# A change to a kernel

A Trainium2 kernel in Tile. Each change is traced through the code before it is run; then its result is given, and at the end why.

## The inputs

From the reference program:

~~~python
D_MODEL = 1024
BATCH = 1
SEQ = 1024
DEPTH = 1
DEC_BATCH = 8
DEC_SEQ = 8
PAST_LEN = 8192
PAGE_SIZE = 128
MIX_WIDTH = D_MODEL
A_GROUPS = 4
A_WIDTH = MIX_WIDTH // 2
A_CH = A_WIDTH // A_GROUPS
CHUNK = 128
R_HEADS = 4
R_WIDTH = MIX_WIDTH - A_WIDTH
R_DK = R_WIDTH // R_HEADS
R_DV = R_WIDTH // R_HEADS
RET_CHUNK = 128
ROPE_BASE = 10000.0
IN_WIDTH = 2 * A_WIDTH + 4 * R_WIDTH
N_MEM = 256
CA_HEADS = 4
CA_DH = D_MODEL // CA_HEADS
PEER_HEADS = 8
PEER_KEYS = 128
PEER_EXPERTS = PEER_KEYS * PEER_KEYS
PEER_TOPK = 16
PEER_DKEY = 256
PEER_DHALF = PEER_DKEY // 2
PEER_BLOCK = 128
ALPHA = (2 * DEPTH) ** 0.25
BETA = (8 * DEPTH) ** -0.25
LN_EPS = 1e-5
kernel_name = 'hybrid_gmlp_retention_peer_step'
_first_inputs = setup_inputs
_narrow_inputs = setup_inputs
~~~

The reference program's inputs, by name, type and shape:

~~~text
x_prompt: float32 [1, 1024, 1024]
x_sample: float32 [8, 8, 1024]
mem_prompt: float32 [1, 256, 1024]
cache_mem_k: float32 [1, 8, 256, 4, 256]
cache_mem_v: float32 [1, 8, 256, 4, 256]
state_ret: float32 [1, 8, 4, 128, 128]
w_in: float32 [1, 1024, 3072]
w_s: float32 [1, 4, 128, 128]
b_s: float32 [1, 4, 128]
gate_ln_g: float32 [1, 4, 128]
gate_ln_b: float32 [1, 4, 128]
ret_gn_g: float32 [1, 4, 128]
ret_gn_b: float32 [1, 4, 128]
w_o: float32 [1, 1024, 1024]
ln1_g: float32 [1, 1024]
ln1_b: float32 [1, 1024]
ca_wq: float32 [1, 1024, 1024]
ca_wk: float32 [1, 1024, 1024]
ca_wv: float32 [1, 1024, 1024]
ca_wo: float32 [1, 1024, 1024]
ln2_g: float32 [1, 1024]
ln2_b: float32 [1, 1024]
peer_wq: float32 [1, 1024, 2048]
peer_subkeys: float32 [1, 8, 2, 128, 128]
peer_u: float32 [1, 16384, 1024]
peer_v: float32 [1, 16384, 1024]
ln3_g: float32 [1, 1024]
ln3_b: float32 [1, 1024]
~~~

## The kernel

This version passes the check below. Parts that the changes do not touch are left out, as marked.

~~~python
from contextlib import ExitStack
import numpy as np
import concourse.bass as bass
import concourse.tile as tile
from concourse import mybir
from concourse._compat import with_exitstack
F32 = mybir.dt.float32
F32R = mybir.dt.float32r
I32 = mybir.dt.int32
U32 = mybir.dt.uint32
AF = mybir.ActivationFunctionType
ALU = mybir.AluOpType
AX = mybir.AxisListType
D = 1024
NT = 8
SMP = 8
KB = 8
GK = 2
ALPHA = 2.0 ** 0.25
EPS = 1e-5
GAM = [1.0 - 2.0 ** (-5.0 - h) for h in range(4)]
BATCHES = [[0, 1], [2, 3, 8], [4, 5], [6, 7]]
TLS = True
MS = ""
SC = 100
GOFF = 0
POFF = 0
DP = 0
JA = (1,1)
OJ = 2
WORD = (2,3,0,4,5,1)
GOK = (2,"w_in",0)
XB = 5
GS = (0,1)
NGB = 1
PL = 1
PD = (1,1)
DO = 15
EA = 1
EB = 1
EC = 1
KV = 1
XG = 1
QG = 0
SG = 0
GD = 3
OI = 4
G1 = 2
G3 = 1
G4 = 1
PQT = 2
PQ = 2
PS = 2
SPREAD = ((0,2,3,5),(0,1,3,4))
PIN = 1
PO = 0
PG = 0
PC = 0
PP = 0
NR = 10
NAT = 4
NA = 12
NG = 6
LAG = 3
NFL = 4
ND = 2
GT = [0,8,5,6,7]
DT = [1,2,3,4]
JORD = ("u0","v0","u8","u5 v8","u6 v5","u7 v6","v7")
FB = 2
COST_G = 1.4
COST_U = 1.9
NEG = -3.0e38
def rows(t):
    return 64 if t == SMP else 128
C_OFF = {}
def _consts():
    f = np.float32
# ... lines 79 to 81 left out
    def put(name, a):
        a = np.asarray(a, np.float64).astype(f)
        full = np.zeros((128, int(np.prod(a.shape[1:]))), f)
        full[: a.shape[0]] = a.reshape(a.shape[0], -1)
        C_OFF[name] = (off[0], full.shape[1])
        off[0] += full.shape[1]
        cols.append(full)
    put("ident", np.eye(128))
    inv = (f(1.0) / (f(10000.0) ** (np.arange(64, dtype=f) / f(64)))).astype(f)
# ... lines 91 to 97 left out
    ROT = np.ascontiguousarray(np.stack([cos, cos, sin, -sin], 2).reshape(9, 128, 256).astype(f))
# ... lines 99 to 107 left out
    put("iota", np.tile(np.arange(128.0)[None], (128, 1)))
    put("i16", np.tile(np.arange(16.0)[None], (128, 1)))
    return np.concatenate(cols, 1)
CONST = _consts()
class Weights:
    def __init__(self, tc, nc, pool, seq, src):
        self.tc = tc
        self.nc, self.pool, self.seq, self.src = nc, pool, seq, src
        self.tiles = {}
        self.loaded = 0
        self.done = 0
        self.load()
    def load(self):
        while self.loaded < len(self.seq) and self.loaded < self.done + NR:
            name, c, k = self.seq[self.loaded]
            w = self.pool.tile([128, 512], F32, name="wr", tag="wr", bufs=NR)
            self.nc.sync.dma_start(w, self.src[name][c, k])
            self.tiles[self.loaded] = w
            self.loaded += 1
    def mm(self, i, grp, p, lT, last):
        for k in range(grp * GK, (grp + 1) * GK):
            u = KB * i + k
            w = self.tiles[u]
            self.nc.tensor.matmul(p, lhsT=lT(k), rhs=w, start=k == 0, stop=k == KB - 1)
            del w
            if last:
                del self.tiles[u]
                self.done += 1
                self.load()
            if k % 2:
                yield 1.3
@with_exitstack
def body(ctx: ExitStack, tc: tile.TileContext, a):
    nc = tc.nc
    if MS:
        ctx.enter_context(tc.manual_schedule(engines={getattr(mybir.EngineType, e) for e in MS.split()}))
    pg = ctx.enter_context(tc.tile_pool(name="pg", bufs=1))
    pc = ctx.enter_context(tc.tile_pool(name="pc", bufs=1, space=bass.MemoryType.PSUM))
    dr = ctx.enter_context(tc.tile_pool(name="dr", bufs=1, space=bass.MemoryType.DRAM))
    fctx, qctx = ExitStack(), ExitStack()
    sb = fctx.enter_context(tc.tile_pool(name="sb", bufs=1))
    sq = qctx.enter_context(tc.tile_pool(name="sq", bufs=1, side="right"))
    pm = fctx.enter_context(tc.tile_pool(name="pm", bufs=1, space=bass.MemoryType.PSUM))
    ps = qctx.enter_context(tc.tile_pool(name="ps", bufs=1, space=bass.MemoryType.PSUM, side="right"))
    def T(shape, tag, bufs=1, dt=F32):
        return sb.tile(shape, dt, name=tag, tag=tag, bufs=bufs)
    def TQ(shape, tag, bufs=1, dt=F32):
        return sq.tile(shape, dt, name=tag, tag=tag, bufs=bufs)
    def TG(shape, tag, bufs=1, dt=F32):
        return pg.tile(shape, dt, name=tag, tag=tag, bufs=bufs)
    cnt = [0]
    def MX():
        return ps.tile([128, 512], F32, name="mx", tag="mx", bufs=1)
    def MM(bi):
        cnt[0] += 1
        if bi < XB and cnt[0] % 3 == 0:
            return MX()
        return pm.tile([128, 512], F32, name="mm", tag="mm", bufs=2)
    def SM():
        return ps.tile([128, 512], F32, name="sm", tag="sm", bufs=2)
    def bc(ap1d, n, P=128):
        return bass.AP(tensor=ap1d.tensor, offset=ap1d.offset, ap=[[0, P], [1, n]])
    cst = TG([128, CONST.shape[1]], "cst")
    nc.scalar.dma_start(cst, a["const"])
    def C(name, P=128):
        o, n = C_OFF[name]
        return cst[:P, o:o + n]
    ident = C("ident")
    i16 = C("i16")
    iota = C("iota")
    gsc = dr.tile([32, 128, 128, 16], F32, name="gsc")
    x2Td = {t: dr.tile([128, 8, 128], F32, name=f"x2T{t}") for t in DT}
    mkd = [dr.tile([128, 4, 256], F32, name=f"mkd{c}") for c in range(2)]
    mvd = [dr.tile([2, 128, 512], F32, name=f"mvd{c}") for c in range(2)]
# ... lines 182 to 184 left out
    seq = []
    plan = []
    for bi in range(len(BATCHES) + 1):
        pq = [(bi - 1, "pq", c) for c in range(4)] if bi else []
        if bi < len(BATCHES):
            names = ("w_in",) * 6 + (() if bi else ("wk",) * 2 + ("wv",) * 2) + ("w_o",) * 2 + ("wq",) * 2 + ("wo",) * 2
            for j, name in enumerate(names):
                plan.append((bi, name, j if j < 6 else j % 2))
                for c in range(4):
                    if pq and SPREAD[bi == 1][c] == j:
                        plan.append(pq[c])
        else:
            plan += pq
    for _, name, c in plan:
        seq += [(name, c, k) for k in range(KB)]
    wsT = T([128, 4, 128], "wsT")
# ... lines 201 to 203 left out
    S = T([128, 4, 128], "S")
    diag = None
    mhalf = TG([128, 1], "mhalf")
    nc.vector.memset(mhalf, -0.5)
    def load_small():
        nc.scalar.dma_start(wsT, a["wsT"])
        nc.scalar.dma_start(wsS, a["wsS"])
        nc.scalar.dma_start(bsT, a["bsT"])
        nc.scalar.dma_start(bsS, a["bsS"])
        nc.vector.tensor_tensor(wsT, wsT, C("tri").unsqueeze(1).to_broadcast([128, 4, 128]), op=ALU.mult)
        nc.vector.tensor_tensor(wsS, wsS, C("tri_s", 64).unsqueeze(1).to_broadcast([64, 4, 64]), op=ALU.mult)
        nc.vector.memset(S, 0.0)
    done = {}
    st = {}
    low = set()
    def pin(x, PIN=1):
        if not PIN:
            return
        n = 0
        for i in reversed(nc.cur_bb.bb.instructions):
            if i is not x.ins and i.engine == x.ins.engine and i.name not in low:
                n += 1
                if n == PIN:
                    tc.add_manual_dep(x.ins, i.name, mybir.DependencyInfo(mybir.DependencyClass.NoSync,
                                                                          mybir.DependencyReason.DATA), reason="order")
                    return
    def stats(src, P, n, tag):
        b = TG([128, 2, 6], "bn_" + tag, 2)
        w = min(n, 512)
        for j in range(n // w):
            nc.vector.bn_stats(b[:P, j, :], src[:, j * w:(j + 1) * w])
        return stats_end(b, P, n // w, tag)
    def stats_end(b, P, n, tag):
        mv = TG([128, 4], "mv_" + tag, 3)
        nc.vector.bn_aggr(mv[:P, 0:2], b[:P, :n, :].rearrange("p a b -> p (a b)"))
        nc.vector.tensor_scalar(mv[:P, 2:3], mv[:P, 1:2], EPS, None, op0=ALU.add)
        nc.gpsimd.tensor_tensor(mv[:P, 2:3], mv[:P, 2:3], mhalf[:P], op=ALU.pow)
        nc.vector.scalar_tensor_tensor(mv[:P, 3:4], mv[:P, 0:1], -1.0, mv[:P, 2:3], op0=ALU.mult, op1=ALU.mult)
        return mv
    def norm(out, src, mv, P):
        nc.scalar.activation(out, src, AF.Identity, bias=mv[:P, 3:4], scale=mv[:P, 2:3])
    def GB():
        return ps.tile([128, 512], F32, name="gb", tag="gb", bufs=NGB)
    def transposes(src, P, n, p=None):
        p = p or SM()
        for j in range(n):
            nc.tensor.transpose(p[:, j * P:(j + 1) * P], src[:P, j * 128:(j + 1) * 128], ident[:P, :P])
        return p
    def post_gate(t, c, p, gl):
        P = rows(t)
# ... lines 254 to 276 left out
    def post_ret(t, h, p, gl):
        P = rows(t)
# ... lines 279 to 281 left out
        q, k, v, sg, kd = (r[:P, j, :] for j in range(5))
# ... lines 283 to 287 left out
        rot = st["rot", t]
# ... lines 289 to 294 left out
        nc.scalar.activation(kd, k, AF.Copy, scale=kdv[:P, kind, h:h + 1])
        yield
        tp = SM()
# ... lines 298 to 341 left out
        on = T([128, 128], "on", 1)
# ... lines 343 to 348 left out
    def aT_tile(t):
        if t == SMP:
            x = T([128, 8, 64], "aT", NA)
            return [x[:, 0:4, :], x[:, 4:8, :]]
        return [T([128, 4, 128], "aT", NA), None]
    def aT_half(t, key, j):
        x = st[key, t]
        if x[j] is None:
            x[j] = T([128, 4, 128], "aT", NA)
        return x[j]
    def copy_to(x, src):
        nc.scalar.activation(x, src, AF.Copy)
    def lhs(key, t):
        x = st[key, t]
        return lambda k: x[k // 4][:, k % 4, :]
    def to_aT(src, t, key):
        P = rows(t)
        st[key, t] = aT_tile(t)
        for j in range(2):
            p = transposes(src[:, j * 512:(j + 1) * 512], P, 4)
            copy_to(aT_half(t, key, j), p[:, :4 * P].rearrange("p (a b) -> p a b", a=4))
    def post_cat(t):
        to_aT(st.pop(("cat", t)), t, "catT")
        yield
    def xslice(t):
        return a["xs"] if t == SMP else a["xp"][t * 128:(t + 1) * 128, :]
    def post_res(t, c, p, key, res, which):
        P = rows(t)
# ... lines 377 to 403 left out
        if key == "x2":
            x2 = dr.tile([P, 1024], F32, name=f"x2d{t}")
# ... lines 406 to 415 left out
    def load_ln(which):
        g = T([128, 2, 1024], "lng", 1)
        for j, n in enumerate("gb"):
            nc.sync.dma_start(g[:, j, :], bc(a[f"ln{which}_{n}"], 1024))
        st["ln", which] = g
# ... lines 421 to 436 left out
    def post_att(t, c, p):
        P = rows(t)
# ... lines 439 to 442 left out
        tp = transposes(qc[:P], P, 4)
# ... lines 444 to 452 left out
        tp = transposes(pr[:P], P, 4)
# ... lines 454 to 466 left out
    def post_att_s(c, p):
# ... lines 468 to 472 left out
        def slot(i):
            i %= 7
            if i < 4:
                return T([128, 2, 256], "gl" if i < 2 else "ret", 2)
            if i < 6:
                return TQ([128, 2, 256], "oj", OJ)
            return big[:, 1536:2048].rearrange("p (a b) -> p a b", a=2)
        def diag(o, i0, load):
            for b in range(4):
                for g in range(4):
                    h, q = g // 2, g % 2
                    r = slot(i0 + 4 * b + g)
                    nc.sync.dma_start(r, load(h, 4 * q + b))
                    for j in range(2):
                        nc.tensor.matmul(o[32 * g:32 * g + 32, :256], lhsT=dg[:, 4 * h + 2 * j + q, 32 * b:32 * b + 32],
                                         rhs=r[:, j, :], start=b == 0 and j == 0, stop=b == 3 and j == 1,
                                         tile_position=(0, 32 * g))
                if b == 1:
                    yield
# ... lines 492 to 496 left out
        tp = transposes(qc[:64], 64, 4)
# ... lines 498 to 501 left out
        mx = T([128, 4], "mx", 2)
        nc.vector.tensor_reduce(mx[:, 0:1], sc[:, :256], axis=AX.X, op=ALU.max, negate=True)
        pr = T([128, 512], "g3", G3)
        nc.scalar.activation(pr[:, :256], sc[:, :256], AF.Exp, bias=mx[:, 0:1], accum_out=mx[:, 1:2])
        nc.vector.reciprocal(mx[:, 1:2], mx[:, 1:2])
        nc.vector.tensor_scalar(pr[:, :256], pr[:, :256], mx[:, 1:2], None, op0=ALU.mult)
        yield
        tp = transposes(pr, 128, 2)
        nc.vector.tensor_copy(dgv.rearrange("p (h m q) b y -> p h m q b y", h=2, m=2),
                              tp[:, :256].rearrange("p (m h q b y) -> p h m q b y", m=2, h=2, q=2, b=4))
        yield
        cp = SM()
        yield from diag(cp, 16, lambda h, b: a["cv"][b].rearrange("(mb p) d -> p mb d", p=128)[
            :, :, c * 512 + h * 256:c * 512 + h * 256 + 256])
        ca = T([128, 512], "g1", G1)
        nc.scalar.activation(ca[:, :256], cp[:, :256], AF.Copy)
        yield
        cp = transposes(ca, 128, 2)
        x = aT_half(t, "caT", c)
        copy_to(x.rearrange("p (h m) t -> p h m t", h=2),
                cp[:, :256].rearrange("p (m h t) -> p h m t", m=2, h=2))
        yield
    def post_peer(t, c, p, sub):
        P = rows(t)
        dn = t in DT
        if c == 0:
            st["eid", t] = TQ([128, 2, 128], "eid", GD + 1)
            if dn:
                done["gw", t] = TQ([128, 128], "gwd", GD)
            else:
                done["gw", t] = TG([128, 128], "gw", NFL)
                done["ix", t] = TG([128, 128], "ix", NFL, I32)
                done["ixT", t] = TG([128, 128], "ixT", NFL, I32)
        q = TQ([128, 512], "pq", PQ)
        nc.scalar.activation(q[:P], p[:P], AF.Copy)
        yield
        tp = transposes(q[:P], P, 4, GB() if QG else None)
        qT = TQ([128, 4, 128], "pqT", PQT)
        nc.scalar.activation(qT[:, :, :P], tp[:, :4 * P].rearrange("p (a b) -> p a b", a=4), AF.Copy)
        yield
        sp = GB() if SG else SM()
        for j in range(4):
            nc.tensor.matmul(sp[:P, j * 128:(j + 1) * 128], lhsT=qT[:, j, :P], rhs=sub[:, j, :], start=True,
                             stop=True)
        s = TQ([128, 512], "ps", PS)
        nc.scalar.activation(s[:P], sp[:P], AF.Copy)
        yield
        sv = TQ([128, 4, 16], "sv", 2)
        si = TQ([128, 4, 16], "si", 2, U32)
        for j in range(4):
            x = s[:P, j * 128:(j + 1) * 128]
# ... lines 553 to 597 left out
        eid = st["eid", t]
        if dn:
            nc.vector.tensor_copy(eid[:, :, c * 32:(c + 1) * 32].rearrange("p c (h e) -> p c h e", h=2), ij)
        else:
            nc.vector.scalar_tensor_tensor(eid[:P, 0, c * 32:(c + 1) * 32].rearrange("p (h e) -> p h e", h=2), ij[:P, 0],
                                           128.0, ij[:P, 1], op0=ALU.mult, op1=ALU.add)
            nc.vector.tensor_copy(done["ix", t][:P, c * 32:(c + 1) * 32], eid[:P, 0, c * 32:(c + 1) * 32])
        gw = done["gw", t]
        sm = TQ([128, 4], "smx", 2)
        nc.vector.tensor_scalar(sm[:P, 0:2], fv[:P, :, 0], -1.0, None, op0=ALU.mult)
        for j in range(2):
            nc.scalar.activation(gw[:P, c * 32 + j * 16:c * 32 + j * 16 + 16], fv[:P, j, :], AF.Exp, bias=sm[:P, j:j + 1],
                                 accum_out=sm[:P, 2 + j:3 + j])
        nc.vector.reciprocal(sm[:P, 2:4], sm[:P, 2:4])
        for j in range(2):
            w = gw[:P, c * 32 + j * 16:c * 32 + j * 16 + 16]
            if EB:
                nc.scalar.activation(w, w, AF.Copy, scale=sm[:P, 2 + j:3 + j])
            else:
                nc.vector.tensor_scalar(w, w, sm[:P, 2 + j:3 + j], None, op0=ALU.mult)
        if t != SMP or c < 3:
            done["u", t, c] = True
        yield
        if c == 3 and dn:
            while st.get("gsl") or not st.get("gok"):
                yield
            st["gsl"] = True
            tp = GB()
            for j, src in enumerate((eid[:, 0, :], eid[:, 1, :], gw)):
                nc.tensor.transpose(tp[:, j * 128:(j + 1) * 128], src, ident)
            kt = TQ([128, 4, 128], "kt", 1)
            tpv = tp[:, :384].rearrange("p (a b) -> p a b", a=3)
            nc.scalar.activation(kt[:, :3, :], tpv, AF.Copy)
            nc.scalar.activation(kt[:, 3, :], tpv[:, 1, :], AF.Copy, scale=-1.0)
            yield
            n = DT.index(t)
            for q in range(8):
                gs = TQ([128, 128, 16], "big")
                for tt in range(0, 16, 4):
                    g4 = MX() if st.get("mxf") and (q * 4 + tt // 4) % GS[1] < GS[0] else GB()
                    tk = q * 16 + tt
                    oj = TQ([128, 4, 128], "oj", OJ)
                    if (q * 4 + tt // 4) % JA[1] < JA[0]:
                        for r in range(4):
                            nc.scalar.activation(oj[:, r, :], iota, AF.Abs, bias=kt[:, 3, tk + r:tk + r + 1])
                        nc.scalar.activation(oj, oj, AF.Relu, bias=1.0, scale=-1.0)
                    else:
                        nc.vector.tensor_tensor(oj, iota.unsqueeze(1).to_broadcast([128, 4, 128]),
                                                kt[:, 1, tk:tk + 4].unsqueeze(2).to_broadcast([128, 4, 128]), op=ALU.is_equal)
                    for r in range(4):
                        oi = TQ([128, 128], "oi", OI)
                        x = nc.vector.tensor_scalar(oi, iota, kt[:, 0, tk + r:tk + r + 1], kt[:, 2, tk + r:tk + r + 1],
                                                op0=ALU.is_equal, op1=ALU.mult)
                        if r == 0:
                            pin(x, PO)
                        x = nc.tensor.matmul(g4[:, r * 128:(r + 1) * 128], lhsT=oj[:, r, :], rhs=oi, start=True,
                                             stop=True)
                        if r == 0:
                            pin(x, PG)
                    nc.scalar.activation(gs[:, :, tt:tt + 4].rearrange("p i t -> p t i"),
                                         g4.rearrange("p (t i) -> p t i", t=4), AF.Copy)
                    if tt % 8 == 4:
                        yield
                nc.sync.dma_start(gsc[8 * n + q], gs)
            st["gsl"] = False
        elif c == 3:
            tp = GB() if XG else SM()
            nc.tensor.transpose(tp[:, :P], eid[:P, 0, :], ident[:P, :P])
            nc.vector.tensor_copy(done["ixT", t][:, :P], tp[:, :P])
            done["v", t] = True
            if t == SMP:
                for x in (done["ix", t], gw):
                    nc.sync.dma_start(x[64:, :64], x[:64, 64:])
                done["u", t, 3] = True
        yield
    active = []
    def add(t, g, low=False):
        active.append((t, g, low))
        step_all()
    def step_all():
        p0 = tc.cur_priority
        tc.cur_priority = max(p0 - POFF * SC, 0)
        for e in list(active):
            tc.cur_priority = p0 + (DP * SC if e[2] else 0)
            n = len(nc.cur_bb.bb.instructions)
            try:
                next(e[1])
            except StopIteration:
                active.remove(e)
            if e[2] and PL:
                low.update(i.name for i in nc.cur_bb.bb.instructions[n:])
        tc.cur_priority = p0
    def drain(t):
        while any(e[0] == t for e in active):
            step_all()
    def post_mem(which, c, mb, p):
# ... lines 694 to 700 left out
        yield
        tp = transposes(mk, 128, 4)
        mt = T([128, 4, 128], "g2", 2)
        nc.vector.tensor_copy(mt, tp.rearrange("p (a b) -> p a b", a=4))
        nc.scalar.dma_start(mkd[c][:, :, mb * 128:(mb + 1) * 128], mt)
        yield
    def load_mem(c):
        mk = T([128, 4, 256], "memk")
        nc.sync.dma_start(mk, mkd[c])
        mv = T([128, 2, 512], "memv")
        nc.sync.dma_start(mv, mvd[c].rearrange("m p d -> p m d"))
        st["mem"] = (mk, mv)
    def load_split(t, key, srcs):
        st[key, t] = aT_tile(t)
        for j in range(2):
            nc.sync.dma_start(aT_half(t, key, j), srcs[:, 4 * j:4 * j + 4, :])
    W = Weights(tc, nc, sb, seq, a)
    KEY = {"w_in": "xT", "w_o": "catT", "wq": "x1T", "wo": "caT", "pq": "x2T", "wk": "memT", "wv": "memT"}
    NCH = {"w_in": 6, "w_o": 2, "wq": 2, "wo": 2, "pq": 4, "wk": 2, "wv": 2}
    def front():
        for i, (bi, name, c) in enumerate(plan):
            batch = BATCHES[bi]
            key = KEY[name]
            if (bi, name, c) == GOK:
                st["gok"] = True
            if bi >= XB and name == "pq":
                st["mxf"] = True
            if plan[i - 1] == (XB - 1, "pq", 3):
                st["mxf"] = True
            if name == "w_in" and c == 0:
                for t in batch:
                    load_split(t, "xT", a["xsT"] if t == SMP else a["xpT"][t])
                    st["rot", t] = T([128, 2, 128], "rot", 3)
                    nc.scalar.dma_start(st["rot", t], a["rot"][t].rearrange("p (a b) -> p a b", a=2))
                if bi == 0:
                    load_small()
            if name == "w_in":
                gl = T([128, 2, 256], "gl", 2)
                for j, n in enumerate("gb"):
                    w = WORD[c]
                    if w < 2:
                        nc.sync.dma_start(gl[:, j, :], bc(a["gate_ln_" + n][w * 256:(w + 1) * 256], 256))
                    else:
                        nc.sync.dma_start(gl[:, j, :128], bc(a["ret_gn_" + n][(w - 2) * 128:(w - 1) * 128], 128))
            if name == "pq" and c == 0:
                while fin[0] + NFL < sum(1 for b in BATCHES[:bi + 1] for x in b if x in GT):
                    yield None
            if name == "pq":
                sub = TQ([128, 4, 128], "sub", 1)
                nc.sync.dma_start(sub, a["subT"][:, 4 * c:4 * c + 4, :])
            if name == "w_o" and c == 0:
                load_ln(1)
            if name == "wo" and c == 0:
                load_ln(2)
            tiles = batch
# ... lines 756 to 764 left out
            for grp in range(KB // GK):
                for t in tiles:
                    P = 128 if key == "memT" else rows(t)
# ... lines 768 to 790 left out
                    elif name == "wq":
                        if c == 1 and t == tiles[0]:
                            for x in tiles:
                                drain(x)
                            load_mem(1)
                        add(t, post_att_s(c, p) if t == SMP else post_att(t, c, p))
                    elif name == "wo":
                        add(t, post_res(t, c, p, "x2", "x1", 2))
                    elif key == "memT":
                        add("m", post_mem(name, c, t, p))
                    else:
                        add(t, post_peer(t, c, p, sub), True)
                    del p
                    yield 0.5
        while any(not e[2] for e in active):
            step_all()
            yield 3.0
    fin = [0]
    phase = [0]
    jobs = []
    for grp in JORD:
        parts = [[(x[0], int(x[1]), k) for k in range(rows(int(x[1])))] if x[0] == "u" else
                 [(x[0], int(x[1]), c * 32 + r) for r in range(32) for c in range(rows(int(x[1])) // 32)] for x in grp.split()]
        n = max(len(p) for p in parts)
        for i in range(n):
            for p in parts:
                jobs += p[i * len(p) // n:(i + 1) * len(p) // n]
    def finish(y, t, lg, lb):
        P = rows(t)
        mv = stats(y[:P], P, 1024, "y")
        norm(y[:P], y[:P], mv, P)
        nc.vector.tensor_mul(y[:P], y[:P], lg[:P])
        nc.vector.tensor_add(y[:P], y[:P], lb[:P])
        nc.scalar.dma_start(a["ys_out"] if t == SMP else a["yp_out"][t * 128:(t + 1) * 128, :], y[:P])
    def dense():
        pd = ctx.enter_context(tc.tile_pool(name="pd", bufs=1))
        pp = ctx.enter_context(tc.tile_pool(name="pp", bufs=1, space=bass.MemoryType.PSUM))
        def TD(shape, tag, bufs=1, dt=F32):
            return pd.tile(shape, dt, name=tag, tag=tag, bufs=bufs)
        def TE(shape, tag, bufs=1, dt=F32):
            return pe[0].tile(shape, dt, name=tag, tag=tag, bufs=bufs)
        def O(i):
            pool, tag = ((pe[1], "oa"), (pe[1], "ob"), (pe[1], "oc"), (pe[1], "od"))[i]
            return pool.tile([128, 512], F32, name=tag, tag=tag, bufs=1)
        def split(hi, lo, raw):
            nc.scalar.activation(hi, raw, AF.Copy)
            nc.vector.tensor_tensor(lo, raw, hi.bitcast(F32), op=ALU.subtract)
        nd = len(DT)
        NB = 128
        xh, xl = (TD([128, 8, nd * 128], f"x{w}", 1, F32R) for w in range(2))
        raw, Uw, Vw, Gb = {}, {}, {}, {}
        def load_u(i):
            if i < NB:
                raw["u", i] = TD([128, 8, 128], "ur", ND)
                nc.sync.dma_start(raw["u", i], a["Ud"][i])
        def load_v(i):
            if i < NB:
                raw["v", i] = TD([128, 1024], "vr", ND)
                nc.sync.dma_start(raw["v", i], a["V"][i * 128:(i + 1) * 128, :])
        def load_g(q):
            if q < NB // 8:
                for h in range(2):
                    Gb[q, h] = TD([128, 16, 8, 16], "G", 3)
                    nc.sync.dma_start(Gb[q, h].rearrange("p g i t -> p g (i t)"),
                                      gsc[16 * h:16 * h + 16, :, 8 * q:8 * q + 8, :].rearrange("g p i t -> p g (i t)"))
        def split_u(i):
            if i < NB:
                h, l = TD([128, 8, 128], "uh", 2, F32R), TD([128, 8, 128], "ul", 2, F32R)
                split(h, l, raw.pop(("u", i)))
                Uw[i] = (h, l)
                load_u(i + ND)
        def split_v(i):
            if i < NB:
                h, l = TE([128, 1024], "vh", FB + 1, F32R), TE([128, 1024], "vl", FB + 1, F32R)
                split(h, l, raw.pop(("v", i)))
                Vw[i] = (h, l)
                load_v(i + ND)
        acc = []
        for n, t in enumerate(DT):
            r = TD([128, 8, 128], "ur", ND)
            nc.sync.dma_start(r, x2Td[t])
            split(xh[:, :, n * 128:(n + 1) * 128], xl[:, :, n * 128:(n + 1) * 128], r)
            del r
            y = TD([128, 1024], "acc", nd)
            nc.sync.dma_start(y, done["x2", t])
            acc.append(y)
        for i in range(ND):
            load_u(i)
            load_v(i)
        split_u(0)
        split_u(1)
        A = {}
        def do_h(i):
            h, l = Uw.pop(i)
            p = pp.tile([128, nd * 128], F32, name="h", tag="h", bufs=2)
            for k in range(8):
                for j, (w, x) in enumerate(((h, xh), (h, xl), (l, xh))):
                    nc.tensor.matmul(p, lhsT=w[:, k, :], rhs=x[:, k, :], start=k == 0 and j == 0, stop=k == 7 and j == 2)
                if k % 2 and k < 7:
                    yield 1.35
            ga = TD([128, nd * 128], "ga", 2)
            nc.scalar.activation(ga, p, AF.Gelu_apprx_tanh)
            gv = ga.rearrange("p (h g t) -> p h g t", h=2, t=16)
            for j in range(2):
                nc.vector.tensor_tensor(gv[:, j], gv[:, j], Gb[i // 8, j][:, :, i % 8, :], op=ALU.mult)
            ah, al = TD([128, nd * 128], "ah", 2 * FB, F32R), TD([128, nd * 128], "al", 2 * FB, F32R)
            split(ah, al, ga)
            A[i] = (ah, al)
            if i % 8 == 7:
                del Gb[i // 8, 0], Gb[i // 8, 1]
                load_g(i // 8 + 1)
        while st.get("gsl") or any(e[0] in DT for e in active):
            step_all()
            yield 1.0
# ... lines 905 to 910 left out
        while active:
            step_all()
            yield 1.0
        qctx.close()
        pe = [ctx.enter_context(tc.tile_pool(name="pe", bufs=1, side="right")),
              ctx.enter_context(tc.tile_pool(name="po", bufs=1, space=bass.MemoryType.PSUM, side="right"))]
        for i in range(FB):
            split_v(i)
        phase[0] = 2
        for f in range(NB // FB):
            for i in range((f + 1) * FB, (f + 2) * FB):
                if i < NB:
                    yield from do_h(i)
                    split_u(i + 2)
                    yield 1.35
            for n, t in enumerate(DT):
                o = [O(2 * (n % 2) + j) for j in range(2)]
                for b in range(FB):
                    i = f * FB + b
                    for ia, iv in ((0, 0), (0, 1), (1, 0)):
                        for j in range(2):
                            nc.tensor.matmul(o[j], lhsT=A[i][ia][:, n * 128:(n + 1) * 128],
                                             rhs=Vw[i][iv][:, j * 512:(j + 1) * 512],
                                             start=b == 0 and ia + iv == 0, stop=b == FB - 1 and ia == 1)
                    if b < FB - 1:
                        yield 1.4
                for j in range(2):
                    y = acc[n][:, j * 512:(j + 1) * 512]
                    nc.vector.scalar_tensor_tensor(y, y, ALPHA if f == 0 else 1.0, o[j], op0=ALU.mult, op1=ALU.add)
                if f == NB // FB - 1:
                    if n == 0:
                        lg, lb = TD([128, 1024], "vr", ND), TD([128, 1024], "vr", ND)
                        nc.sync.dma_start(lg, bc(a["ln3_g"], 1024))
                        nc.sync.dma_start(lb, bc(a["ln3_b"], 1024))
                    finish(acc[n], t, lg, lb)
                if n == nd - 1:
                    for b in range(FB):
                        del A[f * FB + b], Vw[f * FB + b]
                        split_v((f + 1) * FB + b)
                yield 1.4
    def main():
        yield from front()
        fctx.close()
        phase[0] = 1
        yield from dense()
    def gathers():
        Z = TG([128, 8, 64], "Z")
        nc.vector.memset(Z, 0.0)
        bufs = {}
        x2s = {}
        hd = {}
        comb = {}
        wT = {}
        fl = {}
        pend = []
        def use(m):
            kind, t, i = jobs[m]
            P = rows(t)
            g = bufs.pop(m)
            if kind == "u":
                if i == 0:
                    hd[t] = TG([128, 128], "hd", 2)
                p0 = tc.cur_priority
                tc.cur_priority = p0 + DO * SC
                dot = nc.vector.tensor_tensor_reduce(out=g, in0=g, in1=x2s[t], scale=1.0, scalar=0.0, op0=ALU.mult,
                                                     op1=ALU.add, accum_out=hd[t][:, i:i + 1])
                pin(dot, PIN if phase[0] == 0 else PD[phase[0] - 1])
                tc.cur_priority = p0
                if i == P - 1:
                    nc.scalar.activation(hd[t][:, :P], hd[t][:, :P], AF.Gelu_apprx_tanh)
                    nc.vector.tensor_mul(hd[t][:, :P], hd[t][:, :P], done["gw", t][:, :P])
            else:
                c, r = i // 32, i % 32
                if i == 0:
                    tp = pc.tile([128, 512], F32, name="cb", tag="cb", bufs=2)
                    if t == SMP:
                        for j in range(0, 128, P):
                            nc.tensor.matmul(tp[j:j + P, :P], lhsT=hd[t][:, :P], rhs=ident[:, j:j + P], start=True, stop=True,
                                             tile_position=(0, j))
                    else:
                        nc.tensor.transpose(tp[:, :P], hd[t], ident)
                    wT[t] = TG([128, 128], "wT", 1)
                    nc.vector.tensor_copy(wT[t][:, :P], tp[:, :P])
                    comb[t] = [pc.tile([128, 512], F32, name="cb", tag="cb", bufs=2) for _ in range(P // 64)]
                z = (r % 2) * 4
                if c == 0:
                    nc.vector.tensor_copy(Z[:, z:z + P // 32, 31], wT[t][:, :P].rearrange("p (c r) -> p r c", r=32)[:, r, :])
                pend.append((c, r, z, g))
                if len(pend) == 2:
                    for c1, r1, z1, g1 in reversed(pend):
                        q = 2 * (c1 % 2)
                        for n in range(2):
                            nc.tensor.matmul(comb[t][c1 // 2][32 * (q + n):32 * (q + n) + 32, :], lhsT=Z[:, z1 + c1, 31 - r1:63 - r1],
                                                 rhs=g1[:, n * 512:(n + 1) * 512], start=r1 == 0, stop=r1 == 31,
                                                 tile_position=(0, 32 * (q + n)))
                    pend.clear()
                if i == P - 16:
                    fl[t] = TG([128, 1024], "gbuf", NG)
                    nc.sync.dma_start(fl[t][:P], done["x2", t])
                if i == P - 1:
                    fin[0] += 1
                    y = fl.pop(t)
                    f = TG([128, 1024], "gbuf", NG)
                    for c1 in range(P // 32):
                        for n in range(2):
                            q = 32 * (2 * (c1 % 2) + n)
                            nc.scalar.activation(f[32 * c1:32 * c1 + 32, n * 512:(n + 1) * 512], comb[t][c1 // 2][q:q + 32, :], AF.Copy)
                    nc.vector.scalar_tensor_tensor(y[:P], y[:P], ALPHA, f[:P], op0=ALU.mult, op1=ALU.add)
                    del f
                    lb = TG([128, 1024], "gbuf", NG)
                    lg = TG([128, 1024], "gbuf", NG)
                    nc.sync.dma_start(lg, bc(a["ln3_g"], 1024))
                    nc.sync.dma_start(lb, bc(a["ln3_b"], 1024))
                    finish(y, t, lg, lb)
        for m in range(len(jobs) + LAG):
            if m < len(jobs):
                kind, t, i = jobs[m]
                P = rows(t)
                need = ("v", t) if kind == "v" else ("u", t, 3 if t == SMP else i // 32)
                while need not in done:
                    yield None
                if kind == "u" and i == 0:
                    x2s[t] = TG([128, 1024], "x2g", 1)
                    for j in range(0, 128, P):
                        nc.sync.dma_start(x2s[t][j:j + P], done["x2", t])
                g = TG([128, 1024], "gbuf", NG)
                bufs[m] = g
                if kind == "u":
                    nc.gpsimd.indirect_dma_start(out=g, out_offset=None, in_=a["U"],
                                                 in_offset=bass.IndirectOffsetOnAxis(ap=done["ix", t][:, i:i + 1], axis=0))
                else:
                    nc.gpsimd.indirect_dma_start(out=g, out_offset=None, in_=a["V"],
                                                 in_offset=bass.IndirectOffsetOnAxis(ap=done["ixT", t][:, i:i + 1], axis=0))
            if m >= LAG:
                use(m - LAG)
            yield COST_U if m < 128 else COST_G
    clocks = {"f": 0.0, "g": 0.0}
    gens = {"f": main(), "g": gathers()}
    while gens:
        n = min(gens, key=lambda s: clocks[s])
        tc.cur_priority = int(SC * (clocks[n] + (GOFF if n == "g" else 0))) + 100000
        try:
            d = next(gens[n])
        except StopIteration:
            del gens[n]
            continue
        if d is None:
# ... lines 1058 to 1060 left out
def _w(w, n):
    return np.ascontiguousarray(w.reshape(KB, 128, n, 512).transpose(2, 0, 1, 3))
def kernel(**inp):
    import concourse.bacc as _bacc
    import concourse.tile as _tile
    from concourse.bass_utils import run_bass_kernel_spmd as _run
    x = {k: np.asarray(v) for k, v in inp.items()}
    w_in = x["w_in"][0]
    A = np.arange(1024).reshape(2, 4, 128)
    R = np.arange(1024, 3072).reshape(4, 4, 128)
    cols = np.concatenate([np.concatenate([A[0, 2 * c], A[0, 2 * c + 1], A[1, 2 * c], A[1, 2 * c + 1]]) for c in range(2)]
                          + [R[:, h].reshape(-1) for h in range(4)]).reshape(6, 512)[list(WORD)].reshape(-1)
    ins = {
# ... lines 1074 to 1085 left out
        "wsS": np.tile(x["w_s"][0][:, :8, :8], (1, 8, 8)).transpose(2, 0, 1),
        "bsT": x["b_s"][0].T,
        "bsS": np.tile(x["b_s"][0][:, :8], (1, 8)).T,
# ... lines 1089 to 1102 left out
    for n, v in ins.items():
        v = np.ascontiguousarray(v)
        arrays[f"in_{n}_dram"] = v
        args[n] = nc.dram_tensor(f"in_{n}_dram", v.shape, mybir.dt.from_np(v.dtype), kind="ExternalInput").ap()
    for n, s in outs.items():
        args[n] = nc.dram_tensor(f"{n}_dram", s, F32, kind="ExternalOutput").ap()
# ... lines 1109 to 1116 left out
~~~

## The check

Each version is built for the chip and then run in the instruction-level simulator with its race detector on. The run must end, and the outputs must be finite and agree with the reference within bounds. A version can fail by a data race, a semaphore race, a deadlock, NaN or inf, wrong values, a read of memory that it has not written, or a refusal by the build. The simulator fills memory that was never written with NaN and refuses most reads of bytes that still belong to an earlier tile. Tile gives a tile its slot at its first write; tiles of one tag take their slots in the order in which the code first writes them, while other ready work may be reordered; a deadlock over slots is found when the kernel is built.

## Change 1, to the kernel above

~~~diff
--- before.py
+++ after.py
@@ -19,7 +19,7 @@
 ALPHA = 2.0 ** 0.25
 EPS = 1e-5
 GAM = [1.0 - 2.0 ** (-5.0 - h) for h in range(4)]
-BATCHES = [[0, 1], [2, 3, 8], [4, 5], [6, 7]]
+BATCHES = [[0, 1, 8], [2, 3, 4, 5], [6, 7]]
 TLS = True
 MS = ""
 SC = 100
@@ -30,8 +30,8 @@
 OJ = 2
 WORD = (2,3,0,4,5,1)
 GOK = (2,"w_in",0)
-XB = 5
-GS = (0,1)
+XB = 1
+GS = (1,2)
 NGB = 1
 PL = 1
 PD = (1,1)
@@ -43,7 +43,7 @@
 XG = 1
 QG = 0
 SG = 0
-GD = 3
+GD = 4
 OI = 4
 G1 = 2
 G3 = 1
@@ -51,25 +51,25 @@
 PQT = 2
 PQ = 2
 PS = 2
-SPREAD = ((0,2,3,5),(0,1,3,4))
+SPREAD = (0,1,2,3)
 PIN = 1
 PO = 0
 PG = 0
 PC = 0
 PP = 0
-NR = 10
-NAT = 4
-NA = 12
+NR = 9
+NAT = 5
+NA = 13
 NG = 6
 LAG = 3
 NFL = 4
 ND = 2
-GT = [0,8,5,6,7]
-DT = [1,2,3,4]
-JORD = ("u0","v0","u8","u5 v8","u6 v5","u7 v6","v7")
+GT = [0,1,8,6,7]
+DT = [2,3,4,5]
+JORD = ("u0","u1 v0","u8 v1","u6 v8","u7 v6","v7")
 FB = 2
 COST_G = 1.4
-COST_U = 1.9
+COST_F = 1.25
 NEG = -3.0e38
 def rows(t):
     return 64 if t == SMP else 128
@@ -160,9 +160,9 @@
         return ps.tile([128, 512], F32, name="mx", tag="mx", bufs=1)
     def MM(bi):
         cnt[0] += 1
-        if bi < XB and cnt[0] % 3 == 0:
+        if bi == XB and cnt[0] % 4 == 0:
             return MX()
-        return pm.tile([128, 512], F32, name="mm", tag="mm", bufs=2)
+        return pm.tile([128, 512], F32, name="mm", tag="mm", bufs=3)
     def SM():
         return ps.tile([128, 512], F32, name="sm", tag="sm", bufs=2)
     def bc(ap1d, n, P=128):
@@ -191,7 +191,7 @@
             for j, name in enumerate(names):
                 plan.append((bi, name, j if j < 6 else j % 2))
                 for c in range(4):
-                    if pq and SPREAD[bi == 1][c] == j:
+                    if pq and SPREAD[c] == j:
                         plan.append(pq[c])
         else:
             plan += pq
@@ -525,7 +525,7 @@
         P = rows(t)
         dn = t in DT
         if c == 0:
-            st["eid", t] = TQ([128, 2, 128], "eid", GD + 1)
+            st["eid", t] = TQ([128, 2, 128], "eid", 5)
             if dn:
                 done["gw", t] = TQ([128, 128], "gwd", GD)
             else:
@@ -625,10 +625,9 @@
             tp = GB()
             for j, src in enumerate((eid[:, 0, :], eid[:, 1, :], gw)):
                 nc.tensor.transpose(tp[:, j * 128:(j + 1) * 128], src, ident)
-            kt = TQ([128, 4, 128], "kt", 1)
+            kt = TQ([128, 3, 128], "kt", 1)
             tpv = tp[:, :384].rearrange("p (a b) -> p a b", a=3)
-            nc.scalar.activation(kt[:, :3, :], tpv, AF.Copy)
-            nc.scalar.activation(kt[:, 3, :], tpv[:, 1, :], AF.Copy, scale=-1.0)
+            nc.scalar.activation(kt, tpv, AF.Copy)
             yield
             n = DT.index(t)
             for q in range(8):
@@ -637,23 +636,14 @@
                     g4 = MX() if st.get("mxf") and (q * 4 + tt // 4) % GS[1] < GS[0] else GB()
                     tk = q * 16 + tt
                     oj = TQ([128, 4, 128], "oj", OJ)
-                    if (q * 4 + tt // 4) % JA[1] < JA[0]:
-                        for r in range(4):
-                            nc.scalar.activation(oj[:, r, :], iota, AF.Abs, bias=kt[:, 3, tk + r:tk + r + 1])
-                        nc.scalar.activation(oj, oj, AF.Relu, bias=1.0, scale=-1.0)
-                    else:
-                        nc.vector.tensor_tensor(oj, iota.unsqueeze(1).to_broadcast([128, 4, 128]),
-                                                kt[:, 1, tk:tk + 4].unsqueeze(2).to_broadcast([128, 4, 128]), op=ALU.is_equal)
+                    oi = TQ([128, 4, 128], "oi", 2)
+                    for o, w in ((oi, 0), (oj, 1)):
+                        x = nc.vector.tensor_tensor(o, iota.unsqueeze(1).to_broadcast([128, 4, 128]),
+                                                    kt[:, w, tk:tk + 4].unsqueeze(2).to_broadcast([128, 4, 128]), op=ALU.is_equal)
+                        if w == 0:
+                            nc.gpsimd.tensor_tensor(oi, oi, kt[:, 2, tk:tk + 4].unsqueeze(2).to_broadcast([128, 4, 128]), op=ALU.mult)
                     for r in range(4):
-                        oi = TQ([128, 128], "oi", OI)
-                        x = nc.vector.tensor_scalar(oi, iota, kt[:, 0, tk + r:tk + r + 1], kt[:, 2, tk + r:tk + r + 1],
-                                                op0=ALU.is_equal, op1=ALU.mult)
-                        if r == 0:
-                            pin(x, PO)
-                        x = nc.tensor.matmul(g4[:, r * 128:(r + 1) * 128], lhsT=oj[:, r, :], rhs=oi, start=True,
-                                             stop=True)
-                        if r == 0:
-                            pin(x, PG)
+                        nc.tensor.matmul(g4[:, r * 128:(r + 1) * 128], lhsT=oj[:, r, :], rhs=oi[:, r, :], start=True, stop=True)
                     nc.scalar.activation(gs[:, :, tt:tt + 4].rearrange("p i t -> p t i"),
                                          g4.rearrange("p (t i) -> p t i", t=4), AF.Copy)
                     if tt % 8 == 4:
@@ -723,14 +713,13 @@
             key = KEY[name]
             if (bi, name, c) == GOK:
                 st["gok"] = True
-            if bi >= XB and name == "pq":
-                st["mxf"] = True
-            if plan[i - 1] == (XB - 1, "pq", 3):
+            if bi > XB and plan[i - 1][0] == XB:
+                cnt[0] = 0
                 st["mxf"] = True
             if name == "w_in" and c == 0:
                 for t in batch:
                     load_split(t, "xT", a["xsT"] if t == SMP else a["xpT"][t])
-                    st["rot", t] = T([128, 2, 128], "rot", 3)
+                    st["rot", t] = T([128, 2, 128], "rot", 4)
                     nc.scalar.dma_start(st["rot", t], a["rot"][t].rearrange("p (a b) -> p a b", a=2))
                 if bi == 0:
                     load_small()
@@ -810,7 +799,7 @@
     jobs = []
     for grp in JORD:
         parts = [[(x[0], int(x[1]), k) for k in range(rows(int(x[1])))] if x[0] == "u" else
-                 [(x[0], int(x[1]), c * 32 + r) for r in range(32) for c in range(rows(int(x[1])) // 32)] for x in grp.split()]
+                 [(x[0], int(x[1]), c * 32 + r) for b in range(rows(int(x[1])) // 64) for r in range(32) for c in (2 * b, 2 * b + 1)] for x in grp.split()]
         n = max(len(p) for p in parts)
         for i in range(n):
             for p in parts:
@@ -845,7 +834,7 @@
                 nc.sync.dma_start(raw["u", i], a["Ud"][i])
         def load_v(i):
             if i < NB:
-                raw["v", i] = TD([128, 1024], "vr", ND)
+                raw["v", i] = TE([128, 1024], "vr", ND)
                 nc.sync.dma_start(raw["v", i], a["V"][i * 128:(i + 1) * 128, :])
         def load_g(q):
             if q < NB // 8:
@@ -871,12 +860,8 @@
             nc.sync.dma_start(r, x2Td[t])
             split(xh[:, :, n * 128:(n + 1) * 128], xl[:, :, n * 128:(n + 1) * 128], r)
             del r
-            y = TD([128, 1024], "acc", nd)
-            nc.sync.dma_start(y, done["x2", t])
-            acc.append(y)
         for i in range(ND):
             load_u(i)
-            load_v(i)
         split_u(0)
         split_u(1)
         A = {}
@@ -914,6 +899,12 @@
         qctx.close()
         pe = [ctx.enter_context(tc.tile_pool(name="pe", bufs=1, side="right")),
               ctx.enter_context(tc.tile_pool(name="po", bufs=1, space=bass.MemoryType.PSUM, side="right"))]
+        for i in range(ND):
+            load_v(i)
+        for t in DT:
+            y = TE([128, 1024], "acc", nd)
+            nc.sync.dma_start(y, done["x2", t])
+            acc.append(y)
         for i in range(FB):
             split_v(i)
         phase[0] = 2
@@ -939,7 +930,7 @@
                     nc.vector.scalar_tensor_tensor(y, y, ALPHA if f == 0 else 1.0, o[j], op0=ALU.mult, op1=ALU.add)
                 if f == NB // FB - 1:
                     if n == 0:
-                        lg, lb = TD([128, 1024], "vr", ND), TD([128, 1024], "vr", ND)
+                        lg, lb = TE([128, 1024], "vr", ND), TE([128, 1024], "vr", ND)
                         nc.sync.dma_start(lg, bc(a["ln3_g"], 1024))
                         nc.sync.dma_start(lb, bc(a["ln3_b"], 1024))
                     finish(acc[n], t, lg, lb)
@@ -954,7 +945,7 @@
         phase[0] = 1
         yield from dense()
     def gathers():
-        Z = TG([128, 8, 64], "Z")
+        Z = TG([128, 16, 64], "Z")
         nc.vector.memset(Z, 0.0)
         bufs = {}
         x2s = {}
@@ -962,6 +953,7 @@
         comb = {}
         wT = {}
         fl = {}
+        fo = {}
         pend = []
         def use(m):
             kind, t, i = jobs[m]
@@ -982,7 +974,7 @@
             else:
                 c, r = i // 32, i % 32
                 if i == 0:
-                    tp = pc.tile([128, 512], F32, name="cb", tag="cb", bufs=2)
+                    tp = pc.tile([128, 512], F32, name="cb", tag="cb", bufs=1)
                     if t == SMP:
                         for j in range(0, 128, P):
                             nc.tensor.matmul(tp[j:j + P, :P], lhsT=hd[t][:, :P], rhs=ident[:, j:j + P], start=True, stop=True,
@@ -991,30 +983,36 @@
                         nc.tensor.transpose(tp[:, :P], hd[t], ident)
                     wT[t] = TG([128, 128], "wT", 1)
                     nc.vector.tensor_copy(wT[t][:, :P], tp[:, :P])
-                    comb[t] = [pc.tile([128, 512], F32, name="cb", tag="cb", bufs=2) for _ in range(P // 64)]
-                z = (r % 2) * 4
-                if c == 0:
-                    nc.vector.tensor_copy(Z[:, z:z + P // 32, 31], wT[t][:, :P].rearrange("p (c r) -> p r c", r=32)[:, r, :])
-                pend.append((c, r, z, g))
+                    del tp
+                    fo[t] = TG([128, 1024], "fo", 1)
+                h = i // 64
+                if i % 64 == 0:
+                    comb[t] = pc.tile([128, 512], F32, name="cb", tag="cb", bufs=1)
+                z = (r // 4 % 2) * 8
+                if r % 4 == 0 and c % 2 == 0:
+                    nc.vector.tensor_copy(Z[:, z:z + 8, 31].rearrange("p (c r) -> p c r", c=2),
+                                          wT[t][:, c * 32:c * 32 + 64].rearrange("p (c r) -> p c r", c=2)[:, :, r:r + 4])
+                pend.append((c % 2, g))
                 if len(pend) == 2:
-                    for c1, r1, z1, g1 in reversed(pend):
-                        q = 2 * (c1 % 2)
+                    for c1, g1 in reversed(pend):
                         for n in range(2):
-                            nc.tensor.matmul(comb[t][c1 // 2][32 * (q + n):32 * (q + n) + 32, :], lhsT=Z[:, z1 + c1, 31 - r1:63 - r1],
-                                                 rhs=g1[:, n * 512:(n + 1) * 512], start=r1 == 0, stop=r1 == 31,
-                                                 tile_position=(0, 32 * (q + n)))
+                            q = 32 * (2 * c1 + n)
+                            nc.tensor.matmul(comb[t][q:q + 32, :], lhsT=Z[:, z + 4 * c1 + r % 4, 31 - r:63 - r],
+                                             rhs=g1[:, n * 512:(n + 1) * 512], start=r == 0, stop=r == 31, tile_position=(0, q))
                     pend.clear()
+                if i % 64 == 63:
+                    sg = TG([128, 512], "sg", 1)
+                    nc.scalar.activation(sg, comb.pop(t), AF.Copy)
+                    for j in range(4):
+                        nc.sync.dma_start(fo[t][64 * h + 32 * (j // 2):64 * h + 32 * (j // 2) + 32, (j % 2) * 512:(j % 2) * 512 + 512],
+                                          sg[32 * j:32 * j + 32, :])
                 if i == P - 16:
                     fl[t] = TG([128, 1024], "gbuf", NG)
                     nc.sync.dma_start(fl[t][:P], done["x2", t])
                 if i == P - 1:
                     fin[0] += 1
                     y = fl.pop(t)
-                    f = TG([128, 1024], "gbuf", NG)
-                    for c1 in range(P // 32):
-                        for n in range(2):
-                            q = 32 * (2 * (c1 % 2) + n)
-                            nc.scalar.activation(f[32 * c1:32 * c1 + 32, n * 512:(n + 1) * 512], comb[t][c1 // 2][q:q + 32, :], AF.Copy)
+                    f = fo.pop(t)
                     nc.vector.scalar_tensor_tensor(y[:P], y[:P], ALPHA, f[:P], op0=ALU.mult, op1=ALU.add)
                     del f
                     lb = TG([128, 1024], "gbuf", NG)
@@ -1043,7 +1041,7 @@
                                                  in_offset=bass.IndirectOffsetOnAxis(ap=done["ixT", t][:, i:i + 1], axis=0))
             if m >= LAG:
                 use(m - LAG)
-            yield COST_U if m < 128 else COST_G
+            yield COST_F if phase[0] == 0 else COST_G
     clocks = {"f": 0.0, "g": 0.0}
     gens = {"f": main(), "g": gathers()}
     while gens:
~~~

### Trace

1. The hunks, in order.
- Constants: `BATCHES` becomes three batches, with tile 8 in batch 0 and four tiles in batch 1. `XB`, `GS`, `GD`, `NR` 9, `NAT` 5, `NA` 13, `GT`, `DT`, `JORD` and flat `SPREAD` change; `COST_U` becomes `COST_F`.
- `MM`: MX is used when `bi == XB and cnt[0] % 4 == 0`; PSUM tag `mm` goes from 2 to 3.
- `plan`: `SPREAD[c] == j`.
- `post_peer`: `eid` 5 slots, `gwd` 4, `kt` three planes, `oi` [128,4,128] with 2 slots, a new gpsimd multiply, and no pins in the `oi` block.
- `front`: `mxf` condition, `cnt[0] = 0`, `rot` 4 slots.
- `jobs`: v order by pairs of 32-token groups.
- `dense`: `vr` and `acc` move to pool `pe`, loaded after `qctx.close()`.
- `gathers`: `Z` 16 rows, `cb` 1 slot, a single `comb` per 64 tokens, new `sg` and `fo`, DMAs from `sg` to `fo`; the last yield uses `COST_F`.

2. PSUM banks. Before: `cb` 2 + `mm` 2 + `mx` 1 + `sm` 2 + `gb` 1 = 8. After: 1 + 3 + 1 + 2 + 1 = 8, the eight banks the Trainium skill's PSUM page gives. In `dense`, `h` takes 2 of the 3 banks of the closed `pm`, and `oa..od` take the four of the closed `ps`. The sum closes exactly.

3. Live accumulators. `for grp ...: for t in tiles` keeps one PSUM tile per token tile open. Batch 0 has three, from `mm`. Batch 1 has four: can two of them draw MX, or none? Four consecutive counts hold exactly one multiple of 4, so each chunk of four gets three `mm` and one `mx`. The reset `cnt[0] = 0` stands at the start of a plan entry, never inside a chunk. Pq chunks of batch 0 take three `mm` and no MX. Batch 2 takes two. Closed.

4. Does the G build meet a pq accumulator in MX? `mxf` and `gok` are both set at (2,"w_in",0), where `plan[i-1]` is (1,"wo",1). Pq of batch 1 still uses MX afterwards. G starts only in the c == 3 generator. For tile 2 that stage comes after the yields following `q`, `qT`, `s` and `done["u"...]`, so on its fifth step at the earliest. The adds of tiles 2 to 5 give four steps, and the fourth add already holds tile 5's matmuls in the trace. Later MX writes therefore wait on a reader that needs no MX. No cycle appears in the printed lines.

5. `eid`: five slots for the order 0,1,8,2,3,4,5,6,7. Tiles 2 to 5 hold four and tile 6 takes the fifth. Tile 7 needs a release, which tile 2's three transposes into `tp` give; they come soon after (1,pq,3), while tile 7's first write is in the final pq chunks. `gwd` has four slots for four dense tiles. `gw`, `ix`, `ixT` have `NFL` 4 for five tiles: the front waits at (2,pq,0) while fin + 4 < 5, so v0 must finish. That needs u0, u1 and v0 and, with `LAG` 3, the issue of the next three jobs, from u8 and v1, all from batch 0, so the gather generator can reach it.

6. `aT` slots, 13. Start of batch 1: x2T of batch 0 is 2+2+1 = 5 and xT is 8, exactly 13. x2T is finished after (0,pq,3), before catT. wq c=0: x1T 8 plus caT halves 4 = 12. Start of batch 2: x2T 8 plus xT 4 = 12. In the other transitions a tile's old halves have had their last matmul before its new ones are written. Closed.

7. The `oi` block. `tensor_tensor` writes `oi` from `kt[:, 0]`; gpsimd multiplies it by `kt[:, 2]` (gw), both in SBUF, so GPSIMD's lack of PSUM access does not matter. Then `oj` compares `kt[:, 1]`. The matmul reads `oj[:, r, :]` and `oi[:, r, :]`: the same product as the old `tensor_scalar`. Plane 3 of `kt` was read only by the removed Abs branch. Tile tracks the DVE-Pool-PE chain.

8. Job order and pend. For b=0 the order is i = 0,32,1,33,...,31,63; for b=1 it is 64,96,...,95,127. So i%64==0 is first in its half and i%64==63 last; i==127 is the last job. For tile 8 (P=64) only b=0 exists, ending at 63 = P-1. Each pair shares r and hence z, so reading the outer `r`, `z` in the matmul loop is right.

9. `Z`. At r=0, c=0 rows 0..7, column 31 get wT columns 0..3 and 32..35; at r=4 rows 8..15 are filled; at r=8 rows 0..7 again; at r=28, z=8. The matmul reads row z+4*c1+r%4, columns 31-r..62-r, so column 31 lands in output row r. For c=2 the source is columns 64..127. Zeros elsewhere come from the memset of the whole `Z`. Values are right.

10. `comb`. One bank, four quadrants q = 0,32,64,96. start at r==0 clears the bank within its own quadrant, which the Trainium skill's PSUM page says is independent of the others. All 128 partitions × 512 columns are written before the `sg` copy. Does one `cb` slot deadlock? `tp` is read by the copy to `wT` before comb's first matmul; half 0's comb is read by `sg` at i=63 before i=64's tile; v jobs of different tiles never interleave in `JORD`. Closed.

11. `fo`. The DMAs put sg rows 32j at rows 64h+32(j//2), columns (j%2)*512, and j = 2*c1+n matches q. For P=128, h=0,1 cover all rows; for P=64, rows 0..63, and `f[:P]` reads only those. The one slot is freed by the add that reads `f`.

12. `gbuf`: the old code took y, f, lb, lg beside the in-flight gathers; the new one takes y, lb, lg. Demand on six slots falls.

13. `dense`: `load_v` now needs `pe`. Its callers are the new loop after `pe` is made and `split_v`, printed only after that too. `acc` is filled before phase 2 reads it. At the last f, lg and lb take the two `vr` slots after raw 126 and 127 were split. `pd` loses 24 KiB and `pe` becomes 24+16+8 = 48 KiB. Lines 905 to 910 are left out.

14. Space. `pg` grows 2 (Z) + 4 (fo) + 2 (sg) = 8 KiB; `sq` about 3 KiB (eid +1, gwd +0.5, kt -0.5, oi +2); `sb` +2 for aT, +1 for rot, -2 for wr, plus one `NAT` slot whose shape is left out. The total cannot be formed; this stays a risk.

15. Small items: `SPREAD[c]` indexes a flat tuple; at i=0, `bi > XB` is false before `plan[-1]` matters; no printed line still uses `COST_U`. `gsc[8 * n + q]` follows `DT` order, as do `xh` columns and `acc`.

16. Forecast: no printed line gives a fault. The riskiest new access is the reuse of the single `cb` bank, closed by the `sg` copy at i % 64 == 63 before the next half's tile. The remaining doubts are the SBUF total and slot cycles in left-out post functions with four tiles. A pass is expected.

Verdict before the run: it passes the check (chance of passing: 72 in 100).

### Result

The version passed the check. It also gave the right result on a Trainium2 chip.

## Why change 1 passed

A near version was refused by the build:

~~~text
AssertionError: tensor_tensor on nc.gpsimd: is_equal with in0 dt.float32, in1 dt.float32 and out dt.float32 has no Pool-engine datapath: with a floating-point out the Pool engine runs only pow, or add, subtract and mult on floating-point inputs (neuron-cc: NCC_IBIR766 "the Pool engine only supports pow/add/subtract/mult for float TensorTensor", or NCC_IXCG966 / NCC_IXCG083 when in0 is a 32- or 64-bit integer); use nc.vector.tensor_tensor
  line 945, in main: yield from front()
  line 774, in front: step_all()
  line 678, in step_all: next(e[1])
  line 639, in post_peer: nc.gpsimd.tensor_tensor(oj, iota.unsqueeze(1).to_broadcast([128, 4, 128]),
~~~

From that version to this one (the hunks that bear on the fault; 6 others are left out):

~~~diff
--- before.py
+++ after.py
@@ -637,16 +637,12 @@
                     tk = q * 16 + tt
                     oj = TQ([128, 4, 128], "oj", OJ)
-                    nc.gpsimd.tensor_tensor(oj, iota.unsqueeze(1).to_broadcast([128, 4, 128]),
-                                            kt[:, 1, tk:tk + 4].unsqueeze(2).to_broadcast([128, 4, 128]), op=ALU.is_equal)
+                    oi = TQ([128, 4, 128], "oi", 2)
+                    for o, w in ((oi, 0), (oj, 1)):
+                        x = nc.vector.tensor_tensor(o, iota.unsqueeze(1).to_broadcast([128, 4, 128]),
+                                                    kt[:, w, tk:tk + 4].unsqueeze(2).to_broadcast([128, 4, 128]), op=ALU.is_equal)
+                        if w == 0:
+                            nc.gpsimd.tensor_tensor(oi, oi, kt[:, 2, tk:tk + 4].unsqueeze(2).to_broadcast([128, 4, 128]), op=ALU.mult)
                     for r in range(4):
-                        oi = TQ([128, 128], "oi", OI)
-                        x = nc.vector.tensor_scalar(oi, iota, kt[:, 0, tk + r:tk + r + 1], kt[:, 2, tk + r:tk + r + 1],
-                                                op0=ALU.is_equal, op1=ALU.mult)
-                        if r == 0:
-                            pin(x, PO)
-                        x = nc.tensor.matmul(g4[:, r * 128:(r + 1) * 128], lhsT=oj[:, r, :], rhs=oi, start=True,
-                                             stop=True)
-                        if r == 0:
-                            pin(x, PG)
+                        nc.tensor.matmul(g4[:, r * 128:(r + 1) * 128], lhsT=oj[:, r, :], rhs=oi[:, r, :], start=True, stop=True)
                     nc.scalar.activation(gs[:, :, tt:tt + 4].rearrange("p i t -> p t i"),
                                          g4.rearrange("p (t i) -> p t i", t=4), AF.Copy)
~~~

The line most easily broken is the one-hot build in `post_peer`. This version moves work to the Pool engine, and the Pool engine does not run every ALU operation. Both comparisons go through `x = nc.vector.tensor_tensor(o, ..., op=ALU.is_equal)`. Only `nc.gpsimd.tensor_tensor(oi, oi, kt[:, 2, tk:tk + 4]..., op=ALU.mult)` reaches Pool, with float32 inputs, float32 output and both operands in SBUF.

The near version built `oj` with `nc.gpsimd.tensor_tensor(oj, iota..., op=ALU.is_equal)`. Its message names that call: with a floating-point out, Pool runs only pow, or add, subtract and mult on floating-point inputs. That rule comes from the message. `ALU.mult` satisfies it, and so does the `ALU.pow` already in `stats_end`.

The values hold as well: `oi` is `is_equal` against `kt[:, 0]` times `kt[:, 2]`, the product that the old `tensor_scalar` formed. In the gathers, `cb` with one slot stays safe because `tp` is read into `wT` before the first `comb` matmul, and `nc.scalar.activation(sg, comb.pop(t), AF.Copy)` reads each half at `i % 64 == 63`.

The trace in hindsight. The forecast was right. The recount agrees: 8 PSUM banks; 13 `aT` slots at the start of batch 1; `Z` +2, `fo` +4 and `sg` +2 KiB; `pe` 48 KiB.

Step 7 decided the hunk that the near version tests, but it checked only SBUF placement, values and the tracked ordering; it never asked whether Pool runs `mult` on float32, so that risk was closed only in part. Steps 8 to 11 close the gather rewrite.

Steps 4, 6 and 13 lean partly on left-out lines, and step 14 left the SBUF total open. The result settles that the build found space and no slot cycle, and the chip run gave the right values.

To carry over. When a change moves an elementwise `tensor_tensor` to `nc.gpsimd`, check the ALU operation against the dtypes as well as the memory: with a floating-point out, Pool takes pow, or add, subtract and mult on floating-point inputs, while `is_equal` is refused there.
